# A change to a kernel

A Trainium2 kernel in Tile. Each change is traced through the code before it is run; then its result is given, and at the end why.

## The inputs

From the reference program:

~~~python
D_MODEL = 1024
BATCH = 1
SEQ = 512
DEPTH = 2
ATT_HEAD_DIM = 64
ATT_WIDTH = D_MODEL // 2
ATT_HEADS = ATT_WIDTH // ATT_HEAD_DIM
Q_BLOCK = 128
LRU_WIDTH = D_MODEL
LRU_BLOCK_DIM = 64
LRU_BLOCKS = LRU_WIDTH // LRU_BLOCK_DIM
LRU_CONV = 4
LRU_C = 8.0
RWKV_HEAD_DIM = 64
RWKV_WIDTH = D_MODEL // 2
RWKV_HEADS = RWKV_WIDTH // RWKV_HEAD_DIM
DECAY_LORA = 64
AAA_LORA = 64
GATE_LORA = 128
RWKV_GN_EPS = 64e-5
D_FF = ((8 * D_MODEL // 3 + 127) // 128) * 128
N_BRANCH = 3
N_SUB = 3
N_ADA = 3 * N_SUB
LN_EPS = 1e-5
DEEPNORM_ALPHA = (2 * DEPTH) ** 0.25
DEEPNORM_BETA = (8 * DEPTH) ** -0.25
ATT_COLS = 3 * ATT_WIDTH + ATT_HEADS
LRU_COLS = 2 * LRU_WIDTH
RWKV_COLS = 3 * RWKV_WIDTH + DECAY_LORA + AAA_LORA + GATE_LORA
GATE_COLS = N_BRANCH * D_MODEL
D_IN = ATT_COLS + LRU_COLS + RWKV_COLS + GATE_COLS
kernel_name = "hybrid_fox_rglru_rwkv7_macaron_deepnorm"
~~~

The reference program's inputs, by name, type and shape:

~~~text
x: float32 [1, 512, 1024]
c: float32 [1, 1024]
ada_w: float32 [2, 1024, 9216]
ada_b: float32 [2, 9216]
ln_g: float32 [2, 3, 1024]
ln_b: float32 [2, 3, 1024]
ffn_up: float32 [2, 2, 1024, 5632]
ffn_down: float32 [2, 2, 2816, 1024]
w_in: float32 [2, 1024, 8456]
fox_f_bias: float32 [2, 8]
lru_conv_w: float32 [2, 4, 1024]
lru_conv_b: float32 [2, 1024]
lru_ga_w: float32 [2, 16, 64, 64]
lru_ga_b: float32 [2, 1024]
lru_gx_w: float32 [2, 16, 64, 64]
lru_gx_b: float32 [2, 1024]
lru_lambda: float32 [2, 1024]
rwkv_mu: float32 [2, 1792]
rwkv_w0: float32 [2, 512]
rwkv_w2: float32 [2, 64, 512]
rwkv_a0: float32 [2, 512]
rwkv_a2: float32 [2, 64, 512]
rwkv_g2: float32 [2, 128, 512]
rwkv_k_k: float32 [2, 512]
rwkv_k_a: float32 [2, 512]
rwkv_r_k: float32 [2, 8, 64]
rwkv_gn_w: float32 [2, 512]
rwkv_gn_b: float32 [2, 512]
w_proj_a: float32 [2, 512, 1024]
w_proj_b: float32 [2, 1024, 1024]
w_proj_c: float32 [2, 512, 1024]
w_out: float32 [2, 1024, 1024]
~~~

## The kernel

This version passes the check below. Parts that the changes do not touch are left out, as marked.

~~~python
import math
from contextlib import ExitStack
import concourse.bass as bass
import concourse.tile as tile
from concourse import mybir
from concourse._compat import with_exitstack
from concourse.masks import make_identity
F32 = mybir.dt.float32
F32R = mybir.dt.float32r
AF = mybir.ActivationFunctionType
ALU = mybir.AluOpType
PSUM = bass.MemoryType.PSUM
P = 128
S = 512
D = 1024
DFF = 2816
NT = S // P
KB = D // P
ALPHA = 4 ** 0.25
LN_EPS = 1e-5
U8 = mybir.dt.uint8
I32 = mybir.dt.int32
H = 8
DH = 64
NC = S // 64
WBASE = {"raw": 3, "hi": 4}
WEXT = {"raw": 0, "hi": 5}
BANKS = {"g": 2, "s": 3, "r": 2, "c": 1}
WIDE = {"g": "ggrr", "s": "sssc"}
CHUNKS = (4, 4, 4, 5, 5)
GELU = math.sqrt(2 / math.pi)
EXPC = math.exp(-0.5)
GN_EPS = 64e-5
LRU_C = 8.0
GATED = 8
GBUF = 2
O_ATT, O_LRU, O_RWKV, O_GATE = 0, 1544, 3592, 5384
VECS = [("lru_conv_w", 32), ("lru_conv_b", 8), ("lru_ga_b", 8), ("lru_gx_b", 8), ("lru_lambda", 8),
        ("rwkv_mu", 14), ("rwkv_w0", 4), ("rwkv_a0", 4), ("rwkv_k_k", 4), ("rwkv_k_a", 4), ("rwkv_r_k", 4),
        ("rwkv_gn_w", 4), ("rwkv_gn_b", 4)]
HALVES = (("lru_ga_b", 8), ("lru_gx_b", 8), ("rwkv_w0", 4), ("rwkv_a0", 4))
class Trunk:
    def __init__(self, ctx, tc, a, out):
        self.tc, self.nc, self.a, self.out = tc, tc.nc, a, out
        self.bg = []
        self.n = 0
        self.on_pool = False
        self.wmode, self.wcount = "all", {"raw": -1, "hi": -1}
        self.cp = ctx.enter_context(tc.tile_pool(name="const", bufs=1))
        self.wp = ctx.enter_context(tc.tile_pool(name="weights", bufs=1))
        self.sp = ctx.enter_context(tc.tile_pool(name="small", bufs=3))
        self.pp = ctx.enter_context(tc.tile_pool(name="psum", bufs=1, space=PSUM))
        self.wide, self.turn = True, {"g": -1, "s": -1}
        self.dp = ctx.enter_context(tc.tile_pool(name="spill", bufs=1, space=bass.MemoryType.DRAM))
        self.xs = self.dp.tile([S, D], F32, name="xspill")
        self.gd = self.dp.tile([max(GATED, 1), P, S], F32, name="gspill")
        nc, cp = self.nc, self.cp
        self.hhi = cp.tile([P, KB, S], F32R, name="hhi")
        self.hlo = cp.tile([P, KB, S], F32R, name="hlo")
        self.ident = cp.tile([P, P], F32, name="ident")
        make_identity(nc, self.ident)
        self.ones = cp.tile([P, P], F32, name="ones")
        nc.vector.memset(self.ones, 1.0)
        self.mhalf = cp.tile([P, 8], F32, name="mhalf")
        nc.vector.memset(self.mhalf, -0.5)
    def masks(self):
        nc, cp = self.nc, self.cp
        with self.tc.tile_pool(name="mk", bufs=1) as mp:
            s = mp.tile([P, 64], I32, name="mk_s")
            t = mp.tile([P, 64], I32, name="mk_t")
            x = mp.tile([P, 64], I32, name="mk_x")
            e = mp.tile([P, 64], I32, name="mk_e")
            f = mp.tile([P, 64], I32, name="mk_f")
            nc.gpsimd.iota(s, pattern=[[0, 64]], base=0, channel_multiplier=1)
            nc.gpsimd.iota(t, pattern=[[1, 64]], base=0, channel_multiplier=0)
            nc.vector.tensor_scalar(out=s, in0=s, scalar1=63, scalar2=None, op0=ALU.bitwise_and)
            nc.vector.tensor_tensor(out=x, in0=s, in1=t, op=ALU.bitwise_xor)
            self.mq = cp.tile([P, 6, 64], U8, name="mq")
            self.mt = cp.tile([P, 6, 64], U8, name="mt")
            for l in range(6):
                nc.vector.tensor_scalar(out=e, in0=x, scalar1=l, scalar2=None, op0=ALU.arith_shift_right)
                nc.vector.tensor_scalar(out=e, in0=e, scalar1=1, scalar2=None, op0=ALU.is_equal)
                for pos, m in ((t, self.mq), (s, self.mt)):
                    nc.vector.tensor_scalar(out=f, in0=pos, scalar1=l, scalar2=1, op0=ALU.arith_shift_right,
                                            op1=ALU.bitwise_and)
                    nc.vector.tensor_tensor(out=f, in0=f, in1=e, op=ALU.bitwise_and)
                    nc.vector.tensor_copy(m[:, l, :], f)
            nc.vector.tensor_tensor(out=e, in0=t, in1=s, op=ALU.is_gt)
            nc.vector.tensor_tensor(out=f, in0=t, in1=s, op=ALU.is_ge)
            self.amask = cp.tile([P, 2, P], F32, name="amask")
            for par in range(2):
                r0, a0 = (0, 64) if par == 0 else (64, 0)
                nc.vector.tensor_copy(self.amask[:, par, r0 : r0 + 64], f)
                nc.vector.tensor_copy(self.amask[:, par, a0 : a0 + 64], e)
        self.id64 = cp.tile([P, 64], F32, name="id64")
        nc.vector.tensor_copy(self.id64[0:64], self.ident[0:64, 0:64])
        nc.vector.tensor_copy(self.id64[64:P], self.ident[64:P, 64:P])
        self.hones = cp.tile([P, P], F32, name="hones")
        nc.vector.memset(self.hones, 0.0)
        nc.vector.memset(self.hones[0:64, 0:64], 1.0)
        nc.vector.memset(self.hones[64:P, 64:P], 1.0)
        self.causal = cp.tile([P, P], F32, name="causal")
        nc.vector.memset(self.causal, 0.0)
        nc.gpsimd.affine_select(out=self.causal, in_=self.causal, pattern=[[-1, P]], compare_op=ALU.is_ge,
                                fill=-1e30, base=0, channel_multiplier=1)
    def nm(self, s):
        self.n += 1
        return f"{s}_{self.n}"
    def ps(self, tag):
        if self.wide:
            self.turn[tag] = i = (self.turn[tag] + 1) % 4
            tag = WIDE[tag][i]
        return self.pp.tile([P, 512], F32, tag=tag, bufs=BANKS[tag], name=self.nm("p" + tag))
    def open_res(self):
        self.res = ExitStack()
        self.lp = self.res.enter_context(self.tc.tile_pool(name=self.nm("res"), bufs=1, reuse_waits="tile"))
        self.xt = self.lp.tile([P, NT, D], F32, name=self.nm("xt"))
        self.gb = self.lp.tile([P, D], F32, name=self.nm("gb"))
        self.lng = self.lp.tile([P, D], F32, name=self.nm("lng"))
        self.lnb = self.lp.tile([P, D], F32, name=self.nm("lnb"))
    def slot(self, kind):
        nb, ne = WBASE[kind], WEXT[kind]
        if self.wmode == "base" or not ne:
            return self.wp, nb
        if self.wmode == "ext":
            return self.we, ne
        i = self.wcount[kind] = (self.wcount[kind] + 1) % (nb + ne)
        return (self.wp, nb) if i < nb else (self.we, ne)
    def open_we(self):
        self.wes = ExitStack()
        self.we = self.wes.enter_context(self.tc.tile_pool(name=self.nm("we"), bufs=1, reuse_waits="tile"))
        self.ap = self.we
    def raw(self, *aps):
        pool, n = self.slot("raw")
        t = pool.tile([P, 2048], F32, tag="raw", bufs=n, name=self.nm("raw"))
        views, o = [], 0
        for ap in aps:
            k, c = ap.shape[1], ap.shape[2]
            v = t[:, o : o + k * c].rearrange("p (k c) -> p k c", k=k)
            self.nc.sync.dma_start(out=v, in_=ap)
            views.append(v)
            o += k * c
        return views
    def split_w(self, v, pool=None, bufs=None):
        k, c = v.shape[1], v.shape[2]
        if pool is None:
            pool, bufs = self.slot("hi")
        hi = pool.tile([P, k, c], F32R, tag="hi", bufs=bufs, name=self.nm("hi"))
        lo = pool.tile([P, k, c], F32R, tag="lo", bufs=bufs, name=self.nm("lo"))
        self.nc.scalar.activation(hi, v, AF.Copy)
        eng = self.nc.gpsimd if self.on_pool else self.nc.vector
        eng.tensor_tensor(out=lo, in0=v, in1=hi.bitcast(F32), op=ALU.subtract)
        return hi, lo
    def mm3(self, ps, lhi, llo, rhi, rlo, start, stop):
        mm = self.nc.tensor.matmul
        mm(out=ps, lhsT=lhi, rhs=rhi, start=start, stop=False)
        mm(out=ps, lhsT=lhi, rhs=rlo, start=False, stop=False)
        mm(out=ps, lhsT=llo, rhs=rhi, start=False, stop=stop)
    def bg_step(self, n=1):
        for _ in range(n):
            while self.bg:
                try:
                    next(self.bg[0])
                    break
                except StopIteration:
                    self.bg.pop(0)
            if not self.bg:
                return
    def bg_drain(self):
        while self.bg:
            self.bg_step()
    def load_c(self):
        nc = self.nc
        c8 = self.lp.tile([P, D], F32, tag="tmp", bufs=1, name="c8")[0:KB, 0:P]
        nc.sync.dma_start(out=c8, in_=self.a["c"].rearrange("o (k p) -> (o k) p", p=P))
        ps = self.ps("s")
        nc.tensor.transpose(ps[:, 0:KB], c8, self.ident[0:KB, 0:KB])
        self.cact = self.cp.tile([P, KB], F32, name="cact")
        nc.scalar.activation(self.cact, ps[:, 0:KB], AF.Silu)
    def ada_start(self, l, v, acc):
        self.nc.gpsimd.memset(acc, 0.0)
        self.nc.sync.dma_start(out=acc[0:1, :], in_=self.a["ada_b"][l : l + 1, v * D : (v + 1) * D])
        return acc
    def ada(self, l, v, dst, add, mul, acc=None):
        nc = self.nc
        w = self.a["ada_w"][l, :, v * D : (v + 1) * D].rearrange("(k p) f -> p k f", p=P)
        acc = self.ada_start(l, v, self.ap.tile([P, D], F32, tag="acc", bufs=1, name=self.nm("acc"))) if acc is None else acc
        for kk in range(KB // 2):
            (r,) = self.raw(w[:, 2 * kk : 2 * kk + 2, :])
            for i in range(2):
                k = 2 * kk + i
                nc.vector.scalar_tensor_tensor(out=acc, in0=r[:, i, :], scalar=self.cact[:, k : k + 1], in1=acc,
                                               op0=ALU.mult, op1=ALU.add)
            yield
        ps = self.ps("s")
        for k in range(KB):
            nc.tensor.matmul(out=ps[:, k : k + 1], lhsT=acc[:, k * P : (k + 1) * P],
                             rhs=self.ones[:, 0:1], start=True, stop=True)
        nc.scalar.activation(dst, ps[:, 0:KB], AF.Copy, bias=add, scale=mul)
        yield
    def spread(self, g):
        for h in range(2):
            ps = self.ps("s")
            for i in range(4):
                k = 4 * h + i
                self.nc.tensor.matmul(out=ps[:, i * P : (i + 1) * P], lhsT=g[:, k : k + 1].to_broadcast([P, P]),
                                      rhs=self.ident, start=True, stop=True)
            self.nc.vector.tensor_copy(self.gb[:, h * 512 : (h + 1) * 512], ps)
    def col(self, name):
        return self.cp.tile([P, KB], F32, tag=name, bufs=2, name=self.nm(name))
    def rstd(self, ssum, n, eps):
        w = ssum.shape[1]
        v = self.sp.tile([P, w], F32, tag=f"var{w}", bufs=3 if w == 1 else 2, name=self.nm("var"))
        self.nc.vector.tensor_scalar(out=v, in0=ssum, scalar1=1.0 / n, scalar2=eps, op0=ALU.mult, op1=ALU.add)
        r = self.sp.tile([P, w], F32, tag=f"rstd{w}", bufs=3 if w == 1 else 2, name=self.nm("rstd"))
        self.nc.gpsimd.tensor_tensor(out=r, in0=v, in1=self.mhalf[:, 0:w], op=ALU.pow)
        return r
    def stats(self, x, s):
        nc = self.nc
        nm = self.sp.tile([P, 1], F32, tag="nm", name=self.nm("nm"))
        nc.vector.tensor_scalar(out=nm, in0=s, scalar1=-1.0 / D, scalar2=None, op0=ALU.mult)
        junk = self.lp.tile([P, D], F32, tag="xn", bufs=2, name=self.nm("junk"))
        ss = self.sp.tile([P, 1], F32, tag="ss", name=self.nm("ss"))
        nc.scalar.activation(junk, x, AF.Square, bias=nm, accum_out=ss)
        return nm, self.rstd(ss, D, LN_EPS)
    def modulate(self, t, s, sub):
        self.affine(t, self.turned(self.normed(t, s), "s"), *self.mods[sub])
    def normed(self, t, s):
        nc = self.nc
        x = self.xt[:, t, :]
        nm, r = self.stats(x, s)
        nr = self.sp.tile([P, 1], F32, tag="nr", name=self.nm("nr"))
        nc.vector.tensor_tensor(out=nr, in0=nm, in1=r, op=ALU.mult)
        xn = self.lp.tile([P, D], F32, tag="xn", bufs=2, name=self.nm("xn"))
        nc.scalar.activation(xn, x, AF.Identity, bias=nr, scale=r)
        return xn
    def turned(self, xn, tag):
        pss = [self.ps(tag), self.ps(tag)]
        for k in range(KB):
            self.nc.tensor.transpose(pss[k // 4][:, k % 4 * P : (k % 4 + 1) * P], xn[:, k * P : (k + 1) * P], self.ident)
        return pss
    def affine(self, t, pss, sc1, sh, g):
        nc = self.nc
        hf = self.lp.tile([P, KB, P], F32, tag="hf", bufs=1, name=self.nm("hf"))
# ... lines 245 to 255 left out
    def load_ln(self, l, s):
        nc = self.nc
        nc.sync.dma_start(out=self.lng, in_=self.a["ln_g"][l, s : s + 1, :].broadcast_to([P, D]))
        nc.sync.dma_start(out=self.lnb, in_=self.a["ln_b"][l, s : s + 1, :].broadcast_to([P, D]))
    def finish(self, t, pss, nxt, add_alpha):
        nc = self.nc
        x = self.xt[:, t, :]
        tmp = self.lp.tile([P, D], F32, tag="tmp", bufs=1, name=self.nm("tmp"))
        s2 = self.sp.tile([P, 2], F32, tag="s2", name=self.nm("s2"))
# ... lines 265 to 269 left out
        s = self.sp.tile([P, 1], F32, tag="s", name=self.nm("s"))
# ... lines 271 to 273 left out
        s = self.sp.tile([P, 1], F32, tag="s", name=self.nm("s"))
# ... lines 275 to 282 left out
    def token_major(self, acc, lhs, rhs, first, last, kbs, by_tile, then=None):
        todo = [(t, k) for t in range(NT) for k in kbs] if by_tile else [(t, k) for k in kbs for t in range(NT)]
        for t, k in todo:
            tk = slice(t * P, (t + 1) * P)
            (ahi, alo), (whi, wlo) = lhs(k), rhs(k)
            for h in range(2):
                c = slice(h * 512, (h + 1) * 512)
                self.mm3(acc[t][h], ahi[:, tk], alo[:, tk], whi[:, 0, c], wlo[:, 0, c], k == first, k == last)
            if by_tile and k == last and t:
                then(t - 1)
        if by_tile:
            then(NT - 1)
    def accumulators(self, early):
        tags = [early] * 2 + ["g" if early == "s" else "s"] * 2
        return [[self.ps(tag), self.ps(tag)] for tag in tags]
    def ffn(self, l, f, sub, nxt, begin):
        nc = self.nc
        up = self.a["ffn_up"][l, f].rearrange("(k p) f -> p k f", p=P)
        down = self.a["ffn_down"][l, f].rearrange("(k p) f -> p k f", p=P)
        with self.tc.tile_pool(name=self.nm("ffn"), bufs=1, reuse_waits="tile") as fp:
            def up_load(b, n):
                u, g = (up[:, :, o + b * P : o + (b + n) * P] for o in (0, DFF))
                if n == 2:
                    (u,), (g,) = self.raw(u), self.raw(g)
                else:
                    u, g = self.raw(u, g)
                return [[r[:, :, i * P : (i + 1) * P] for r in (u, g)] for i in range(n)]
            def up_mm(pss, ws, a, b):
                for ps, w in zip(pss, ws):
                    self.gemm_part(ps, w, a, b)
            def up_act(pss, hi, lo):
                su = fp.tile([P, S], F32, tag="su", bufs=2, name=self.nm("su"))
                nc.scalar.activation(su, pss[0], AF.Silu)
                nc.vector.tensor_tensor(out=su, in0=pss[1], in1=su, op=ALU.mult)
                self.split_act(su, hi, lo)
            b0 = 0
            for c, n in enumerate(CHUNKS):
# ... lines 320 to 323 left out
                ahi = fp.tile([P, n, S], F32R, tag="ahi", name=self.nm("ahi"))
                alo = fp.tile([P, n, S], F32R, tag="alo", name=self.nm("alo"))
# ... lines 326 to 358 left out
                for j in range(0, n, 2):
                    m = min(2, n - j)
                    (r,) = self.raw(down[:, b0 + j : b0 + j + m, :])
                    for i in range(m):
                        if last and j + i == WEXT["hi"]:
# ... lines 364 to 367 left out
                def evict(t):
                    x = self.xt[:, t, :]
                    tmp = self.lp.tile([P, D], F32, tag="tmp", bufs=1, name=self.nm("tmp"))
                    for h in range(2):
                        cc = slice(h * 512, (h + 1) * 512)
                        nc.vector.tensor_tensor(out=tmp[:, cc], in0=acc[t][h], in1=self.gb[:, cc], op=ALU.mult)
                        nc.vector.scalar_tensor_tensor(out=x[:, cc], in0=x[:, cc], scalar=ALPHA if c == 0 else 1.0,
                                                       in1=tmp[:, cc], op0=ALU.mult, op1=ALU.add)
# ... lines 376 to 380 left out
    def load_vecs(self, l):
        nc, cp = self.nc, self.cp
        rows = sum(n for _, n in VECS)
        vcol = cp.tile([P, rows], F32, tag="vcol", bufs=2, name=self.nm("vcol"))
        self.voff = {}
        t = self.lp.tile([P, D], F32, tag="tmp", bufs=1, name=self.nm("vrow"))[0:rows, 0:P]
# ... lines 387 to 401 left out
        omu = cp.tile([P, 14], F32, tag="omu", bufs=2, name=self.nm("omu"))
        oka = cp.tile([P, 4], F32, tag="oka", bufs=2, name=self.nm("oka"))
# ... lines 404 to 406 left out
        half = cp.tile([P, 24], F32, tag="vhalf", bufs=2, name=self.nm("vhalf"))
# ... lines 408 to 414 left out
    def vec(self, name, i, n=1):
        o = self.voff[name] + i
        return self.vcol[:, o : o + n]
    def tanh_half(self, out, src, name, i):
        o = sum(n for k, n in HALVES[: [k for k, _ in HALVES].index(name)]) + i
        self.nc.scalar.activation(out, src, AF.Tanh, bias=self.vhalf[:, o : o + 1], scale=0.5)
    def softplus_neg(self, y, pool, tag):
        nc = self.nc
        shape = list(y.shape)
        T = lambda n: pool.tile(shape, F32, tag=tag + n, name=self.nm(tag + n))
# ... lines 425 to 437 left out
        nc.vector.tensor_tensor(out=p, in0=p, in1=e, op=ALU.add)
        return p
    def gemm_fm(self, w, ps):
        self.gemm_part(ps, self.split_w(w), 0, S)
    def gemm_part(self, ps, ws, a, b):
        hi, lo = ws
        for k in range(KB):
            self.mm3(ps[:, a:b], hi[:, k, :], lo[:, k, :], self.hhi[:, k, a:b], self.hlo[:, k, a:b], k == 0, k == KB - 1)
    def shift(self, ps, i, dst):
        nc = self.nc
        nc.scalar.activation(dst, ps, AF.Copy, scale=self.omu[:, i : i + 1])
        nc.vector.scalar_tensor_tensor(out=dst[:, 1:S], in0=ps[:, 0 : S - 1], scalar=self.vec("rwkv_mu", i),
                                       in1=dst[:, 1:S], op0=ALU.mult, op1=ALU.add)
    def split_act(self, src, hi, lo):
        self.nc.scalar.activation(hi, src, AF.Copy)
        self.nc.vector.tensor_tensor(out=lo, in0=src, in1=hi.bitcast(F32), op=ALU.subtract)
    def rwkv_pair(self, l, p, rp):
        nc = self.nc
        V = lambda name: self.vec("rwkv_" + name, p)
        Z = lambda n: rp.tile([P, S], F32, tag="z", bufs=7, name=self.nm(n))
        T1 = lambda n, shape: rp.tile(shape, F32, tag=n, bufs=1, name=self.nm(n))
# ... lines 459 to 461 left out
        w2a2, g2 = T1("w2a2", [P, P]), T1("g2", [P, P])
# ... lines 463 to 472 left out
        L = Z("L")
# ... lines 474 to 481 left out
        Pp = T1("Pp", [P, NC, 65])
# ... lines 483 to 493 left out
        rn = self.sp.tile([P, 8], F32, tag="rn", bufs=2, name=self.nm("rn"))
# ... lines 495 to 504 left out
        AR = T1("AR", [P, NT, 4, 64])
# ... lines 506 to 515 left out
        pc = self.sp.tile([P, NC], F32, tag="pc", bufs=2, name=self.nm("pc"))
# ... lines 517 to 532 left out
        UV = T1("UV", [P, NC, P])
# ... lines 534 to 540 left out
        KT = T1("KT", [P, NC, P])
# ... lines 542 to 552 left out
        AM = T1("AM", [P, 2, NC, P])
# ... lines 554 to 568 left out
        Q = T1("Q", [P, 8, 64])
        T, Y = (Z(n).rearrange("p (u c) -> p u c", u=8) for n in "TY")
        for m in (Q, T):
            nc.gpsimd.tensor_copy(m, self.id64.unsqueeze(1).to_broadcast([P, 8, 64]))
        HV = ((slice(0, 64), 1, 0), (slice(64, P), 0, 64))
        def xt(half, u):
            r, par, c0 = HV[half]
            return AM[r, u // 4, 2 * (u % 4) + par, c0 : c0 + 64]
        def rounds(lhs, rhs, w=64, o=0):
            ps = [self.ps("r"), self.ps("r")]
            rows = [slice(64 * half + o, 64 * half + o + w) for half in range(2)]
            for u in range(8):
                for half in range(2):
                    mm(out=ps[half][rows[half], u * w : (u + 1) * w], lhsT=lhs(half, u), rhs=rhs(half, u), start=True, stop=True)
            return [ps[half][rows[half], 0 : 8 * w].rearrange("p (u c) -> p u c", u=8) for half in range(2)]
        def pred(dst, mask, src):
            for half in range(2):
                r = HV[half][0]
                nc.vector.copy_predicated(dst[r], mask[r].unsqueeze(1).to_broadcast([64, 8, 64]), src[half])
        of = lambda m: (lambda half, u: m[HV[half][0], u, :])
# ... lines 589 to 619 left out
        S0, SP, UX = T1("S0", [P, P]), T1("SP", [P, P]), T1("UX", [P, P])
# ... lines 621 to 651 left out
                    stt(out=S0[r, r], in0=pst[r], scalar=pc[r, c : c + 1], in1=SP[r, r], op0=ALU.mult, op1=ALU.add)
            nc.vector.tensor_copy(Yt[rv, t, :], px[rv])
            yield
        y3 = Yt.rearrange("p t (h v) -> p (t h) v", h=2)
        sm = self.sp.tile([P, 8], F32, tag="gsum", bufs=2, name=self.nm("gsum"))
        nc.vector.tensor_reduce(out=sm, in_=y3, op=ALU.add, axis=mybir.AxisListType.X)
        ts(out=sm, in0=sm, scalar1=-1.0 / DH, scalar2=None, op0=ALU.mult)
        bc = lambda v: v.unsqueeze(2).to_broadcast([P, 8, DH])
        tt(out=y3, in0=y3, in1=bc(sm), op=ALU.add)
        yq = Z("yq")
        act(yq, Yt.rearrange("p t c -> p (t c)"), AF.Square)
        sv = self.sp.tile([P, 8], F32, tag="gvar", bufs=2, name=self.nm("gvar"))
        nc.vector.tensor_reduce(out=sv, in_=yq.rearrange("p (g v) -> p g v", v=DH), op=ALU.add, axis=mybir.AxisListType.X)
        rg = self.rstd(sv, DH, GN_EPS)
        tt(out=y3, in0=y3, in1=bc(rg), op=ALU.mult)
        yield
        py = self.ps("r")
        for t in range(NT):
            nc.tensor.transpose(py[:, t * P : (t + 1) * P], Yt[:, t, :], self.ident)
        o = Z("o")
        act(o, py, AF.Identity, bias=V("gn_b"), scale=V("gn_w"))
        tt(out=o, in0=o, in1=bv, op=ALU.add)
        pg = self.ps("r")
        mm(out=pg, lhsT=g2, rhs=self.sgl, start=True, stop=True)
        tt(out=self.rout[:, p, :], in0=o, in1=pg, op=ALU.mult)
        yield
    def fox_prelude(self, l, ap):
        nc = self.nc
        (w,) = self.raw(self.w_in[:, :, 1536:1544])
        hi, lo = self.split_w(w)
        fb = ap.tile([P, H], F32, tag="fbias", name=self.nm("fbias"))
        nc.scalar.dma_start(out=fb, in_=self.a["fox_f_bias"][l : l + 1, :].broadcast_to([P, H]))
        ps = self.ps("s")
        for k in range(KB):
            self.mm3(ps[0:H, :], hi[:, k, :], lo[:, k, :], self.hhi[:, k, :], self.hlo[:, k, :], k == 0, k == KB - 1)
        yf = ap.tile([P, S], F32, tag="e", bufs=2, name=self.nm("yf"))[0:H, :]
        nc.vector.tensor_copy(yf, ps[0:H, :])
        ps = self.ps("s")
        for t in range(NT):
            nc.tensor.transpose(ps[:, t * H : (t + 1) * H], yf[:, t * P : (t + 1) * P], self.ident[0:H, 0:H])
        y = ap.tile([P, NT, H], F32, tag="fy", name=self.nm("fy"))
        nc.vector.tensor_tensor(out=y, in0=ps[:, 0 : NT * H].rearrange("p (t h) -> p t h", t=NT),
                                in1=fb.unsqueeze(1).to_broadcast([P, NT, H]), op=ALU.add)
        sp = self.softplus_neg(y, ap, "fsp")
        ps = self.ps("s")
        for t in range(NT):
            nc.tensor.transpose(ps[0:H, t * P : (t + 1) * P], sp[:, t, :], self.ident)
        nF = ap.tile([P, S], F32, tag="e", bufs=2, name=self.nm("nF"))[0:H, :]
        ones = self.ones[0:H, 0:1].to_broadcast([H, S])
        nc.vector.tensor_tensor_scan(out=nF, data0=ones, data1=ps[0:H, :], initial=0.0, op0=ALU.mult, op1=ALU.add)
        nc.vector.tensor_scalar(out=nF, in0=nF, scalar1=8.0, scalar2=None, op0=ALU.mult)
        self.nF = self.dp.tile([H, S], F32, tag="nF", bufs=2, name=self.nm("nFd"))
        nc.sync.dma_start(out=self.nF, in_=nF)
    def fox_pair(self, l, p, ap):
        nc = self.nc
        mm = nc.tensor.matmul
        qs = ap.tile([P, S], F32, tag="q", bufs=1, name=self.nm("q"))
        ks = ap.tile([P, S], F32, tag="k", bufs=1, name=self.nm("k"))
        vs = ap.tile([P, NT, P], F32, tag="v", bufs=1, name=self.nm("v"))
        nc.scalar.activation(qs, self.gemm("aq", p), AF.Copy)
        yield 5.2
        nc.vector.tensor_copy(ks, self.gemm("ak", p))
        yield 5.2
        vf = ap.tile([P, S], F32, tag="e", bufs=2, name=self.nm("vf"))
        nc.vector.tensor_copy(vf, self.gemm("av", p))
        pv = self.ps("s")
        for t in range(NT):
            nc.tensor.transpose(pv[:, t * P : (t + 1) * P], vf[:, t * P : (t + 1) * P], self.ident)
        nc.scalar.activation(vs.rearrange("p t c -> p (t c)"), pv, AF.Copy)
        yield 5.2
        ot = ap.tile([P, NT, P], F32, tag="ot", bufs=1, name=self.nm("ot"))
        for hh in range(2):
            h = 2 * p + hh
            r = slice(64 * hh, 64 * hh + 64)
            fb = ap.tile([P, S], F32, tag="fb", bufs=2, name=self.nm("fb"))
            nc.sync.dma_start(out=fb, in_=self.nF[h : h + 1, :].broadcast_to([P, S]))
            yield 0.9
            for i in range(NT):
                n = i * P
                fm = ap.tile([P, P], F32, tag="fm", bufs=2, name=self.nm("fm"))
                nc.gpsimd.tensor_tensor(out=fm, in0=fb[:, n : n + P], in1=self.causal, op=ALU.add)
                sc = self.ps("s")
                mm(out=sc[:, 0 : n + P], lhsT=qs[r, n : n + P], rhs=ks[r, 0 : n + P], start=True, stop=True)
                e = ap.tile([P, S], F32, tag="e", bufs=2, name=self.nm("e"))
                m = self.sp.tile([P, 2], F32, tag="mx", name=self.nm("mx"))
                nc.vector.tensor_tensor_reduce(out=e[:, n : n + P], in0=sc[:, n : n + P], in1=fm, scale=0.125,
                                               scalar=-3e38, op0=ALU.add, op1=ALU.max, accum_out=m[:, 0:1])
                last = m[:, 0:1]
                if i:
                    nc.vector.tensor_tensor_reduce(out=e[:, 0:n], in0=sc[:, 0:n], in1=fb[:, 0:n], scale=0.125,
                                                   scalar=last, op0=ALU.add, op1=ALU.max, accum_out=m[:, 1:2])
                    last = m[:, 1:2]
                nm = self.sp.tile([P, 1], F32, tag="nmx", name=self.nm("nmx"))
                nc.vector.tensor_scalar(out=nm, in0=last, scalar1=-1.0, scalar2=None, op0=ALU.mult)
                rs = self.sp.tile([P, 1], F32, tag="rsum", name=self.nm("rsum"))
                nc.scalar.activation(e[:, 0 : n + P], e[:, 0 : n + P], AF.Exp, bias=nm, accum_out=rs)
                nc.vector.reciprocal(rs, rs)
                yield 0.2 * (i + 1)
                pt = self.ps("s")
                for j in range(i + 1):
                    nc.tensor.transpose(pt[:, j * P : (j + 1) * P], e[:, j * P : (j + 1) * P], self.ident)
                et = ap.tile([P, S], F32, tag="et", bufs=2, name=self.nm("et"))
                if i % 2:
                    nc.scalar.activation(et[:, 0 : n + P], pt[:, 0 : n + P], AF.Copy)
                else:
                    nc.vector.tensor_copy(et[:, 0 : n + P], pt[:, 0 : n + P])
                po = self.ps("s")
                for j in range(i + 1):
                    mm(out=po[:, 0:64], lhsT=et[:, j * P : (j + 1) * P], rhs=vs[:, j, hh * 64 : hh * 64 + 64],
                       start=j == 0, stop=j == i)
                nc.vector.tensor_scalar(out=ot[:, i, hh * 64 : hh * 64 + 64], in0=po[:, 0:64], scalar1=rs, scalar2=None,
                                        op0=ALU.mult)
                yield 0.25 * (i + 1)
        po = self.ps("s")
        for t in range(NT):
            nc.tensor.transpose(po[:, t * P : (t + 1) * P], ot[:, t, :], self.ident)
        nc.scalar.activation(self.aout[:, p, :], po, AF.Copy)
        yield 0.5
    def mix_branches(self, l):
        nc = self.nc
        w = self.w_in
        self.wide, self.on_pool = False, True
        with self.tc.tile_pool(name=self.nm("rk"), bufs=1, reuse_waits="tile") as rp:
            self.reset = rp.tile([P, S], F32, tag="reset", name=self.nm("reset"))
            nc.gpsimd.memset(self.reset, 1.0)
            nc.gpsimd.memset(self.reset.rearrange("p (c t) -> p c t", c=NC)[:, :, 0:1], 0.0)
            self.lora = rp.tile([P, S], F32, tag="lora", name=self.nm("lora"))
            self.sgl = rp.tile([P, S], F32, tag="sgl", name=self.nm("sgl"))
            self.pend, self.early = {}, {}
            first = (("wl", 0), ("gl", 0), ("k", 0), ("aq", 0))
            for i, key in enumerate(first):
                ps = self.ps("g" if i < 2 else "s")
                self.early[key] = (ps, self.split_w(self.wcols(*key)))
                self.gemm_part(*self.early[key], 0, 256)
            for key in first:
                self.gemm_part(*self.early[key], 256, S)
            for i, dst in ((0, self.lora), (1, self.sgl)):
                self.shift(self.gemm(("wl", "gl")[i], 0), 12 + i, dst)
            nc.scalar.activation(self.lora[0:64, :], self.lora[0:64, :], AF.Tanh)
            nc.scalar.activation(self.sgl, self.sgl, AF.Tanh, scale=0.5)
            nc.gpsimd.tensor_scalar(out=self.sgl, in0=self.sgl, scalar1=0.5, scalar2=0.5, op0=ALU.mult, op1=ALU.add)
            A = (x for p in range(4) for x in self.rwkv_pair(l, p, rp))
            C = self.gates(l, rp)
            na, steps, ng = 0, 4 * 37, 0
            done, total = 0.0, 4 * 28.0 + 8 * 12.3
            for B in (self.fox(l), self.lru(l)):
                for cost in B:
                    done += cost
                    while na < steps * done / total:
                        with self.tc.high_priority(30):
                            next(A, None)
                        na += 1
                    while ng < GATED * done / total:
                        next(C, None)
                        ng += 1
            for _ in A:
                na += 1
            for _ in C:
                pass
            self.asteps = na
    def gates(self, l, rp):
        for n in range(GATED):
            (w,) = self.raw(self.w_in[:, :, O_GATE + n * P : O_GATE + (n + 1) * P])
            ps = self.ps("g")
            self.gemm_fm(w, ps)
            g = rp.tile([P, S], F32, tag="gate", bufs=GBUF, name=self.nm("gate"))
            self.nc.scalar.activation(g, ps, AF.Tanh, scale=0.5)
            self.nc.scalar.dma_start(out=self.gd[n], in_=g)
            yield
    def rcol(self, key, p):
        o = {"k": O_RWKV + 512, "r": O_RWKV, "v": O_RWKV + 1024, "wl": O_RWKV + 1536, "gl": O_RWKV + 1664,
             "aq": 0, "ak": 512, "av": 1024}[key] + p * P
        return self.w_in[:, :, o : o + P]
    def wcols(self, key, p):
        if (key, p) not in self.pend:
            other = {"k": ("r", p), "aq": ("ak", p), "v": ("v", p + 1), "av": ("av", p + 1), "wl": ("gl", 0)}[key]
            self.pend[key, p], self.pend[other] = self.raw(self.rcol(key, p), self.rcol(*other))
        return self.pend.pop((key, p))
    def gemm(self, key, p):
        if (key, p) in self.early:
            return self.early.pop((key, p))[0]
        ps = self.ps("g")
        self.gemm_part(ps, self.split_w(self.wcols(key, p)), 0, S)
        return ps
    def fox(self, l):
        with self.tc.tile_pool(name=self.nm("at"), bufs=1, reuse_waits="tile") as ap:
            self.fox_prelude(l, ap)
            yield 3.0
            for p in range(4):
                yield from self.fox_pair(l, p, ap)
    def lru(self, l):
        nc = self.nc
        act, tt, stt = nc.scalar.activation, nc.vector.tensor_tensor, nc.vector.scalar_tensor_tensor
        with self.tc.tile_pool(name=self.nm("lru"), bufs=1, reuse_waits="tile") as lp:
            bds = [[lp.tile([P, P], F32, tag=f"bd{i}{g}", name=self.nm("bd")) for g in range(2)] for i in range(2)]
            for t in bds[0] + bds[1]:
                nc.gpsimd.memset(t, 0.0)
            tiny = lp.tile([P, 1], F32, tag="tiny", name=self.nm("tiny"))
            nc.vector.memset(tiny, 1e-35)
            sp = self.softplus_neg(self.vec("lru_lambda", 0, 8), lp, "lsp")
            half = [lp.tile([P, 8], F32, tag=t, name=self.nm(t)) for t in ("cnh", "cposh")]
            for h, c in zip(half, (-LRU_C / 2, LRU_C / 2)):
                nc.vector.tensor_scalar(out=h, in0=sp, scalar1=c, scalar2=None, op0=ALU.mult)
            Z = lambda n: lp.tile([P, S], F32, tag="z", bufs=10, name=self.nm(n))
            for jj in range(0, KB, 2):
                pair = []
                for j in (jj, jj + 1):
                    bd = bds[j % 2]
                    for g, name in enumerate(("lru_ga_w", "lru_gx_w")):
                        for hh in range(2):
                            r = slice(64 * hh, 64 * hh + 64)
                            nc.sync.dma_start(out=bd[g][r, r], in_=self.a[name][l, 2 * j + hh])
                    wx, wy = self.raw(self.w_in[:, :, O_LRU + j * P : O_LRU + (j + 1) * P],
                                      self.w_in[:, :, O_LRU + D + j * P : O_LRU + D + (j + 1) * P])
                    px = self.ps("g")
                    self.gemm_fm(wx, px)
                    xc = Z("xc")
                    cw = lambda i: self.vec("lru_conv_w", i * 8 + j)
                    act(xc, px, AF.Identity, bias=self.vec("lru_conv_b", j), scale=cw(3))
                    for d in (1, 2, 3):
                        stt(out=xc[:, d:S], in0=px[:, 0 : S - d], scalar=cw(3 - d), in1=xc[:, d:S], op0=ALU.mult, op1=ALU.add)
                    yield 5.2
                    py = self.ps("g")
                    self.gemm_fm(wy, py)
                    yield 5.2
                    ge = Z("ge")
                    act(ge, py, AF.Square)
                    nc.vector.tensor_scalar(out=ge, in0=ge, scalar1=GELU * 0.044715, scalar2=GELU, op0=ALU.mult, op1=ALU.add)
                    tt(out=ge, in0=ge, in1=py, op=ALU.mult)
                    act(ge, ge, AF.Tanh)
                    stt(out=ge, in0=ge, scalar=1.0, in1=py, op0=ALU.add, op1=ALU.mult)
                    pr, pi = self.ps("s"), self.ps("s")
                    nc.tensor.matmul(out=pr, lhsT=bd[0], rhs=xc, start=True, stop=True)
                    nc.tensor.matmul(out=pi, lhsT=bd[1], rhs=xc, start=True, stop=True)
                    t, i, a = Z("t"), Z("i"), Z("a")
                    self.tanh_half(t, pr, "lru_ga_b", j)
                    self.tanh_half(i, pi, "lru_gx_b", j)
                    act(a, t, AF.Exp, bias=half[0][:, j : j + 1], scale=half[0][:, j : j + 1])
                    act(t, t, AF.Tanh, bias=half[1][:, j : j + 1], scale=half[1][:, j : j + 1])
                    stt(out=i, in0=i, scalar=1.0, in1=xc, op0=ALU.add, op1=ALU.mult)
                    a2 = xc
                    act(a2, a, AF.Square)
                    stt(out=t, in0=a2, scalar=1.0, in1=t, op0=ALU.add, op1=ALU.mult)
                    pair.append((j, ge, t, i, a))
                    yield 1.9
                for j, ge, t, i, a in pair:
                    act(t, t, AF.Sqrt, bias=tiny, scale=1.0 / 16)
                for j, ge, t, i, a in pair:
                    tt(out=i, in0=i, in1=t, op=ALU.mult)
                    nc.vector.tensor_tensor_scan(out=i, data0=a, data1=i, initial=0.0, op0=ALU.mult, op1=ALU.add)
                    nc.gpsimd.tensor_tensor(out=self.bout[:, j, :], in0=i, in1=ge, op=ALU.mult)
    def mix_merge(self, l):
        nc = self.nc
        br = ((self.a["w_proj_a"], 4, self.aout), (self.a["w_proj_b"], 8, self.bout), (self.a["w_proj_c"], 4, self.rout))
        self.wide, self.on_pool = True, False
        with self.tc.tile_pool(name=self.nm("mg"), bufs=1, reuse_waits="tile") as mp:
            m = mp.tile([P, KB, S], F32, tag="m", name=self.nm("m"))
            self.ap = mp
            for b, (wp, n, src) in enumerate(br):
                wp = wp[l].rearrange("(k p) f -> p k f", p=P)
                hi = [mp.tile([P, S], F32R, tag="ohi", bufs=8, name=self.nm("ohi")) for k in range(n)]
                lo = [mp.tile([P, S], F32R, tag="olo", bufs=8, name=self.nm("olo")) for k in range(n)]
                for k in range(n):
                    self.split_act(src[:, k, :], hi[k], lo[k])
                for jj in range(0, KB, 2):
                    c2 = slice(jj * P, (jj + 2) * P)
                    early = b * KB + jj < GATED
                    if not early:
                        (wg,) = self.raw(self.w_in[:, :, O_GATE + b * D + jj * P : O_GATE + b * D + (jj + 2) * P])
                    (wo,) = self.raw(wp[:, :, c2])
                    for i in range(2):
                        j = jj + i
                        ci = slice(i * P, (i + 1) * P)
                        g = mp.tile([P, S], F32, tag="gate", bufs=3, name=self.nm("gate"))
                        if early:
                            nc.sync.dma_start(out=g, in_=self.gd[b * KB + j])
                        else:
                            pg = self.ps("g")
                            self.gemm_fm(wg[:, :, ci], pg)
                            nc.scalar.activation(g, pg, AF.Tanh, scale=0.5)
                        po = self.ps("g")
                        whi, wlo = self.split_w(wo[:, :, ci])
                        for k in range(n):
                            self.mm3(po, whi[:, k, :], wlo[:, k, :], hi[k], lo[k], k == 0, k == n - 1)
                        if b == 0:
                            nc.vector.scalar_tensor_tensor(out=m[:, j, :], in0=g, scalar=1.0, in1=po, op0=ALU.add, op1=ALU.mult)
                        else:
                            nc.vector.scalar_tensor_tensor(out=g, in0=g, scalar=1.0, in1=po, op0=ALU.add, op1=ALU.mult)
                            nc.vector.tensor_tensor(out=m[:, j, :], in0=m[:, j, :], in1=g, op=ALU.add)
                        self.bg_step()
            for j in range(KB):
                nc.scalar.activation(self.hhi[:, j, :], m[:, j, :], AF.Copy, scale=0.5)
                nc.vector.scalar_tensor_tensor(out=self.hlo[:, j, :], in0=m[:, j, :], scalar=0.5,
                                               in1=self.hhi[:, j, :].bitcast(F32), op0=ALU.mult, op1=ALU.subtract)
    def mixer(self, l, nxt):
        nc = self.nc
        self.wmode = "base"
        self.vcol, self.omu, self.oka, self.vhalf = self.vecs[l]
        self.w_in = self.a["w_in"][l].rearrange("(k p) f -> p k f", p=P)
        with self.tc.tile_pool(name=self.nm("mix"), bufs=1, reuse_waits="tile") as self.mp:
            T = lambda n, k: self.mp.tile([P, k, S], F32, tag=n, name=self.nm(n))
            self.aout, self.rout, self.bout = T("aout", 4), T("rout", 4), T("bout", 8)
            self.mix_branches(l)
            self.mix_merge(l)
        self.open_res()
        self.open_we()
        self.load_ln(l, 1)
        for t in range(NT):
            nc.scalar.dma_start(out=self.xt[:, t, :], in_=self.xs[t * P : (t + 1) * P, :])
        wo = self.a["w_out"][l].rearrange("(k p) f -> p k f", p=P)
        self.bg_drain()
        self.spread(self.mods[l, 1][2])
        self.wmode = "ext"
        with self.tc.tile_pool(name=self.nm("wx"), bufs=1, reuse_waits="tile") as xp:
            acc = self.accumulators("s")
            ws = []
            for k in range(0, KB, 2):
                (r,) = self.raw(wo[:, k : k + 2, :])
                ws += [self.split_w(r[:, i : i + 1, :], *((xp, KB - WEXT["hi"]) if k + i >= WEXT["hi"] else ()))
                       for i in range(2)]
            self.token_major(acc, lambda k: (self.hhi[:, k, :], self.hlo[:, k, :]), lambda k: ws[k], 0, KB - 1,
                             range(KB), True, lambda t: self.finish(t, acc[t], nxt, ALPHA))
        self.wmode = "base"
    def ada_job(self, l, sub, accs=(None, None)):
        sh, sc1, g = self.col("sh"), self.col("sc1"), self.col("gate")
        yield from self.ada(l, 3 * sub, sh, 0.0, 1.0, accs[0])
        yield from self.ada(l, 3 * sub + 1, sc1, 1.0, 1.0, accs[1])
        self.mods[l, sub] = (sc1, sh, g)
        yield from self.ada(l, 3 * sub + 2, g, 0.0, 1.0 if sub == 1 else 0.5)
        self.ready.add((l, sub))
    def run(self, plan):
        nc = self.nc
        self.mods, self.ready, self.vecs = {}, set(), {}
        self.open_res()
        self.open_we()
        l, sub = plan[0]
        self.load_c()
        accs = [self.ada_start(l, 3 * sub + i, self.lp.tile([P, D], F32, tag=tag, bufs=1, name=self.nm("acc")))
                for i, tag in enumerate(("tmp", "hf"))]
        for t in range(NT):
            nc.sync.dma_start(out=self.xt[:, t, :], in_=self.a["x"][0, t * P : (t + 1) * P, :])
        pss = []
        for t in range(NT):
            s = self.sp.tile([P, 1], F32, tag="s", name=self.nm("s"))
            junk = self.lp.tile([P, D], F32, tag="xn", bufs=2, name=self.nm("junk"))
            nc.scalar.activation(junk, self.xt[:, t, :], AF.Copy, accum_out=s)
            xn = self.normed(t, s)
            if t < 3:
                pss.append(self.turned(xn, "sgg"[t]))
        self.bg.append(self.ada_job(l, sub, accs))
        while plan[0] not in self.mods:
# ... lines 1003 to 1029 left out
_INS = ["x", "c", "ada_w", "ada_b", "ln_g", "ln_b", "ffn_up", "ffn_down", "w_in", "fox_f_bias",
# ... lines 1031 to 1033 left out
DEPTH = 2
PLAN = [(l, s) for l in range(DEPTH) for s in range(3)]
@with_exitstack
def trunk(ctx: ExitStack, tc: tile.TileContext, a, out, plan=PLAN):
    Trunk(ctx, tc, a, out).run(plan)
def kernel(**inputs):
# ... lines 1040 to 1044 left out
    for name in _INS:
        v = np.ascontiguousarray(inputs[name])
        arrays[f"in_{name}_dram"] = v
        a[name] = nc.dram_tensor(f"in_{name}_dram", v.shape, mybir.dt.from_np(v.dtype), kind="ExternalInput").ap()
    out = nc.dram_tensor("out_0_dram", (S, D), F32, kind="ExternalOutput").ap()
    with tile.TileContext(nc) as tc:
        trunk(tc, a, out)
    r = run_bass_kernel_spmd(nc, [arrays], core_ids=[0])
    return r.results[0]["out_0_dram"].reshape(1, S, D)
~~~

## The check

Each version is built for the chip and then run in the instruction-level simulator with its race detector on. The run must end, and the outputs must be finite and agree with the reference within bounds. A version can fail by a data race, a semaphore race, a deadlock, NaN or inf, wrong values, a read of memory that it has not written, or a refusal by the build. The simulator fills memory that was never written with NaN and refuses most reads of bytes that still belong to an earlier tile. Tile gives a tile its slot at its first write; tiles of one tag take their slots in the order in which the code first writes them, while other ready work may be reordered; a deadlock over slots is found when the kernel is built. The race detector takes semaphore waits and drains, with what follows from them, as order. Queue order serves between TensorE's matmuls and transposes, except in the row-tile case below; on another engine it does not order a compute instruction's write after an earlier compute instruction's read, whatever the distance. It also counts as data races, when nothing orders them, two engines on one PSUM bank and 32-partition quadrant, reads included; two matmuls from different row tiles of one tiling mode into one bank and quadrant; and two Pool instructions in which different Q7 cores both read or both write the same 16 partitions, the cores being counted from each operand's start partition. A wait on an engine's compute instruction covers its earlier compute instructions. Most reads of SBUF or PSUM bytes last written under another tensor's name are refused, padding included.

## Change 1, to the kernel above

~~~diff
--- before.py
+++ after.py
@@ -32,7 +32,7 @@
 EXPC = math.exp(-0.5)
 GN_EPS = 64e-5
 LRU_C = 8.0
-GATED = 8
+GATED = 20
 GBUF = 2
 O_ATT, O_LRU, O_RWKV, O_GATE = 0, 1544, 3592, 5384
 VECS = [("lru_conv_w", 32), ("lru_conv_b", 8), ("lru_ga_b", 8), ("lru_gx_b", 8), ("lru_lambda", 8),
@@ -824,7 +824,9 @@
         return self.w_in[:, :, o : o + P]
     def wcols(self, key, p):
         if (key, p) not in self.pend:
-            other = {"k": ("r", p), "aq": ("ak", p), "v": ("v", p + 1), "av": ("av", p + 1), "wl": ("gl", 0)}[key]
+            if key in ("v", "av"):
+                return self.raw(self.rcol(key, p))[0]
+            other = {"k": ("r", p), "aq": ("ak", p), "wl": ("gl", 0)}[key]
             self.pend[key, p], self.pend[other] = self.raw(self.rcol(key, p), self.rcol(*other))
         return self.pend.pop((key, p))
     def gemm(self, key, p):
~~~

### Trace

1. Hunk 1 raises `GATED` from 8 to 20. This touches DRAM tile `gd`, the trips of `gates`, its pacing in `mix_branches`, and the `early` branch in `mix_merge`. Hunk 2 changes `wcols`: keys "v" and "av" load one 128-column block per call through `raw` and return view 0. Their pair entries leave the dictionary. Tags touched include "raw" (3 slots in base mode), "gate", and PSUM "g".

2. Indices of the spill. `gd` is `[max(GATED, 1), P, S]`, now 20 blocks of 256 KiB in DRAM, so SBUF does not grow. `gates` reads columns `O_GATE + n * P`. Trip 0 takes 5384..5511, trip 10 takes 6664..6791, and trip 19 takes 7816..7943. The gate section has 3072 columns and ends at 8456. All trips lie inside.

3. Are all 20 blocks written before the merge? Fox yields 3.0 plus 4 × 26.9 = 110.6, and lru 8 × 12.3 = 98.4, giving 209.0 of 210.4. At the end 20 × 209.0 / 210.4 = 19.87, so `while ng < ...` reaches ng = 20. `for _ in C: pass` would exhaust the rest anyway. The twentieth `next` runs n = 19 including its DMA.

4. Merge side. `early = b * KB + jj < GATED`: b=0 and b=1 are early throughout. For b=2, jj=0 gives 16 and jj=2 gives 18, both early, while jj=4 gives 20, not early. Reads reach `gd[19]` at j=3, the last block written. Since 20 is even, no pair is split between modes. `wg` is read only under `else`, where it was assigned in the same jj trip.

5. For b ≥ 1 an early g now arrives by DMA and is overwritten by `scalar_tensor_tensor(out=g, in0=g, ...)`, then added to m. The AP is identical for input and output, and only one operand, po, is in PSUM. The next tenant of the "gate" slot waits on the tile's release. The value is the same tanh of 0.5 × the same gemm, computed while `hhi`/`hlo` still hold the mixer input: they are rewritten only in the final loop of `mix_merge`.

6. DRAM order. `self.nc.scalar.dma_start(out=self.gd[n], in_=g)` writes and `nc.sync.dma_start(out=g, in_=self.gd[...])` reads. The Trainium skill's DMA page says that a dependent DMA needs the first one's completion semaphore. `gd` is a pool tile, so its read after write, and layer 1's write after layer 0's read, are tracked and get waits.

7. New `wcols` path. `self.raw(self.rcol(key, p))[0]` has an AP of [128, 8, 128]. It fills floats 0..1023 of a 2048-float tile, and `split_w` reads only that view, so no unwritten half is read. For v with p=0..3 the columns start at 4616, 4744, 4872, 5000; for av at 1024, 1152, 1280, 1408. These are the same blocks that the old pair fetched. Does anything still expect a `pend` entry for v or av? Without one, the first test is true and the new return fires for every p. The keys "r", "ak" and "gl" are still put there by "k", "aq" and "wl".

8. Can raw slots deadlock with 12 more loads? At start wl/gl, k0/r0 and aq0/ak0 take slots 0, 1, 2. The first is finished within the early loop, leaving r0 and ak0 pending. The prelude, v0 and gate loads can cycle through the remaining slot. Mid-run, held views are at most one r and one ak in fox, or one r and one `wy` in `lru`, since v(p+1) and av(p+1) are no longer kept. Each new raw tile therefore finds a slot whose reads stand earlier in the code.

9. PSUM "g" has two slots in `mix_branches`. `py` is held across `yield 5.2`, during which a gate can be issued. The gate takes the other slot and drains by its own tanh. If a left-out `rwkv_pair` line also holds a "g" tile there, the gate waits on py's readers: Square, tensor_scalar, multiply, Tanh and stt. None of them needs a new "g" tile or the gate. The left-out lines of `rwkv_pair` are not guessed at. "hi"/"lo" tiles are consumed within each gemm after the early block.

10. Wide rotation in the merge. Former `ps("g")` calls numbered 8 + 32 = 40; now 20 + 8 = 28. Both are multiples of 4, so the later turn is unchanged. `bg_step` count stays 24, and early trips hold one raw tile instead of two. The SBUF "gate" tags keep 2 and 3 buffers.

11. Weighing. Bounds, coverage, values and raw-slot lifetimes all close. The riskiest new access is the merge reading `gd[8..19]` and modifying g in place, closed by the tracked tile `gd` and the full run of `C`. A remaining doubt is slot order around the unseen part of `rwkv_pair`. The forecast is a pass.

Verdict before the run: it passes the check (chance of passing: 87 in 100).

### Result

The version passed the check.

## Why change 1 passed

A near version deadlocked:

~~~text
DeadlockException: Deadlock detected!
Tile Pp_1067_6132 (needed by I-6133, InstMemset from kernel.py::483) is waiting for a slot of tag 'Pp' of pool 'rk_485' (bufs=1); all of that tag's slots are held by Pp_788_4769.
Tile raw_700_4335 (needed by I-4336, InstDMACopy from kernel.py::140) is waiting for a slot of tag 'raw' of pool 'weights' (bufs=3); all of that tag's slots are held by raw_549_3576, raw_575_3727, raw_691_4243.
Tile fm_755_4655 (needed by I-4656, InstTensorTensor from kernel.py::732) is waiting for a slot of tag 'fm' of pool 'at_504' (bufs=2); all of that tag's slots are held by fm_732_4601, fm_741_4620.
[cut]
~~~

From that version to this one:

~~~diff
--- before.py
+++ after.py
@@ -825,5 +825,7 @@
     def wcols(self, key, p):
         if (key, p) not in self.pend:
-            other = {"k": ("r", p), "aq": ("ak", p), "v": ("v", p + 1), "av": ("av", p + 1), "wl": ("gl", 0)}[key]
+            if key in ("v", "av"):
+                return self.raw(self.rcol(key, p))[0]
+            other = {"k": ("r", p), "aq": ("ak", p), "wl": ("gl", 0)}[key]
             self.pend[key, p], self.pend[other] = self.raw(self.rcol(key, p), self.rcol(*other))
         return self.pend.pop((key, p))
~~~

The weak point is the three "raw" slots of `WBASE`. A paired load keeps its tile until the second view is popped, and Tile grants slots of one tag in code order.

In the near version, during fox pair 1, `ak` 1 and `av` 1 are both pending. `v` 1 likely is too, though its call stands in left-out lines. That fills all three slots. The yield after `aq` 1 moves `done` from 29.9 to 35.1. With 20 gates the gate count target goes from 2.84 to 3.34, so a fourth gate asks for a raw tile right there, before the code that reads `ak` 1. The message fits: raw_700 waits while raw_549, raw_575 and raw_691 hold every slot. Which view each holds is likely, not printed.

`return self.raw(self.rcol(key, p))[0]` leaves no `v` or `av` view pending. At most one `r` and one other view, `ak` in fox or `wy` in `lru`, stay held, so one slot keeps cycling. The message gives the slot wait; the code gives the holders.

The original kernel has the old pairing as well. There 8 gates make the same target 1.14 to 1.33, and 3.18 to 3.38 in pair 3, so no gate starts in either window.

On a chip. No chip run of this version is shown, and a pass in the simulator leaves that open.

The trace in hindsight. The forecast was right. Step 8 decided it, by noting that v(p+1) and av(p+1) are no longer kept; it rested partly on left-out `rwkv_pair` lines.

Step 8 is false in "12 more loads": each layer's branches make 16 more, 12 for gates and 4 because `v` and `av` now load four times each instead of twice.

Step 9 is false in "py's readers: Square, tensor_scalar, multiply, Tanh and stt". The tensor_scalar and the Tanh read only `ge`; three instructions read `py`.

Step 11 names the `gd` read as the riskiest access, while the near version's run points to raw slots. The pass settles the doubt about slot order around the unseen part of `rwkv_pair`.

To carry over. When more loads are interleaved into generators that share a slot tag, count the views still pending at each yield, and check whether a new load falls where they fill every slot.
